# A change to a kernel

A Trainium2 kernel in Tile for eight cores. Each change is traced through the code before it is run; then its result is given, and at the end why.

## The inputs

From the reference program:

~~~python
D_MODEL = 1024
BATCH = 1
SEQ = 256
DEPTH = 1
HEAD_DIM = 64
RWKV_HEADS = 8
RWKV_WIDTH = RWKV_HEADS * HEAD_DIM
DECAY_LORA = 64
AAA_LORA = 64
GATE_LORA = 128
RWKV_PROJ_WIDTH = 3 * RWKV_WIDTH + DECAY_LORA + AAA_LORA + GATE_LORA
GN_EPS = 64e-5
MOBA_HEADS = 8
MOBA_WIDTH = MOBA_HEADS * HEAD_DIM
MOBA_BLOCK = 256
MOBA_TOP_K = 3
MOBA_Q_CHUNK = 64
IN_WIDTH = RWKV_PROJ_WIDTH + 3 * MOBA_WIDTH + 2 * D_MODEL
N_EXPERTS = 32
EXPERT_TOP_K = 4
D_FF = D_MODEL
SWIGLU_LIMIT = 7.0
SWIGLU_ALPHA = 1.702
RMS_EPS = 1e-5
GATE_NEG = -1e30
kernel_name = "hybrid_rwkv7_moba_moe_adaln_block"
_drawn_inputs = setup_float32
def setup_float32(seed: int = 0) -> dict:
    key = jax.random.key(0)
    ks = jax.random.split(key, 32)
    D, F, E = D_MODEL, D_FF, N_EXPERTS
    nrm = lambda k, shape, s: jax.random.normal(k, shape, jnp.float32) * s
    return {
        "x": nrm(ks[0], (BATCH, SEQ, D), 1.0),
        "c": nrm(ks[1], (BATCH, D), 1.0),
        "w_ada": nrm(ks[2], (D, 6 * D), D ** -0.5),
        "b_ada": nrm(ks[3], (6 * D,), 0.02),
        "norm1_g": 1.0 + nrm(ks[4], (D,), 0.02),
        "w_in": nrm(ks[5], (D, IN_WIDTH), D ** -0.5),
        "rwkv_mu": jax.random.uniform(ks[6], (RWKV_PROJ_WIDTH,), jnp.float32),
        "rwkv_w0": jax.random.uniform(ks[7], (RWKV_WIDTH,), jnp.float32, -6.0, -1.0),
        "rwkv_w2": nrm(ks[8], (DECAY_LORA, RWKV_WIDTH), 0.1 * DECAY_LORA ** -0.5),
        "rwkv_a0": nrm(ks[9], (RWKV_WIDTH,), 0.5),
        "rwkv_a2": nrm(ks[10], (AAA_LORA, RWKV_WIDTH), 0.1 * AAA_LORA ** -0.5),
        "rwkv_g2": nrm(ks[11], (GATE_LORA, RWKV_WIDTH), GATE_LORA ** -0.5),
        "rwkv_k_k": 0.85 + nrm(ks[12], (RWKV_WIDTH,), 0.02),
        "rwkv_k_a": 1.0 + nrm(ks[13], (RWKV_WIDTH,), 0.02),
        "rwkv_r_k": nrm(ks[14], (RWKV_HEADS, HEAD_DIM), 0.1),
        "rwkv_ln_w": 1.0 + nrm(ks[15], (RWKV_WIDTH,), 0.02),
        "rwkv_ln_b": nrm(ks[16], (RWKV_WIDTH,), 0.02),
        "w_branch_a": nrm(ks[17], (RWKV_WIDTH, D), RWKV_WIDTH ** -0.5),
        "w_branch_b": nrm(ks[18], (MOBA_WIDTH, D), MOBA_WIDTH ** -0.5),
        "w_out": nrm(ks[19], (D, D), D ** -0.5),
        "norm2_g": 1.0 + nrm(ks[20], (D,), 0.02),
        "router_w": nrm(ks[21], (D, E), D ** -0.5),
        "router_b": nrm(ks[22], (E,), 0.01),
        "exp_w_gate": nrm(ks[23], (E, D, F), D ** -0.5),
        "exp_b_gate": nrm(ks[24], (E, F), 0.02),
        "exp_w_up": nrm(ks[25], (E, D, F), D ** -0.5),
        "exp_b_up": nrm(ks[26], (E, F), 0.02),
        "exp_w_down": nrm(ks[27], (E, F, D), F ** -0.5),
        "exp_b_down": nrm(ks[28], (E, D), 0.02),
        "normf_g": 1.0 + nrm(ks[29], (D,), 0.02),
    }
def setup_float32(seed=0):
    import zlib
    import numpy as np
    out = dict(_drawn_inputs(seed))
    spreads = {}
    factors = {'rwkv_w2': 3.357,
     'rwkv_ln_w': 10.514,
     'rwkv_ln_b': 11.446,
     'router_b': 9.14,
     'exp_b_gate': 8.0,
     'exp_b_up': 21.741,
     'exp_b_down': 8.0,
     'normf_g': 26.751,
     'norm2_g': 4.015}
    for name, (base, spread) in spreads.items():
        noise = np.random.default_rng([zlib.crc32(name.encode()), seed]).standard_normal(out[name].shape)
        drawn = base * np.exp(spread * noise) if base else spread * noise
        out[name] = __import__('jax').numpy.asarray(drawn.astype(out[name].dtype))
    for name, factor in factors.items():
        out[name] = (out[name] * factor).astype(out[name].dtype)
    return out
def setup_inputs():
    return {k: jnp.asarray(v).astype(jnp.bfloat16) for k, v in setup_float32(0).items()}
~~~

## The kernel

This version passes the check below. Parts that the changes do not touch are left out, as marked.

~~~python
import math
from concourse import mybir
import concourse.bass as bass
AX = ("core_a", "core_b", "hbm")
BF = mybir.dt.bfloat16
F32 = mybir.dt.float32
OP = mybir.AluOpType
ACTF = mybir.ActivationFunctionType
AXL = mybir.AxisListType
CAP = 96
C2 = 80
RING = 24
WA, WB = 1, 2
EXTRA = 5
DEPTH = 3
GATE1, GATE2, GATE3 = 11, 13, 16
NEG = -1.0e30
RD = mybir.dt.float32r
FH = mybir.dt.float16
def input_shard_spec():
    return {
        "w_ada": (None, AX),
# ... lines 23 to 45 left out
def kernel(tc, ins, outs):
    nc = tc.nc
    out = outs[0]
    ENG = mybir.EngineType
    SYNC = mybir.DependencyInfo(mybir.DependencyClass.Sync, mybir.DependencyReason.DATA)
    V, S, G, T = nc.vector, nc.scalar, nc.gpsimd, nc.tensor
# ... lines 52 to 56 left out
    ):
        cnt = [0]
        cur = [ap_]
        def sb(shape, dt, name=None, pool=None):
            cnt[0] += 1
            return (pool or cur[0]).tile(shape, dt, name=name or f"t{cnt[0]}")
        def ps(shape=(128, 512), dt=F32):
            cnt[0] += 1
            return pp.tile(list(shape), dt, name=f"p{cnt[0]}", tag="bank")
# ... lines 66 to 80 left out
        ) as cc:
            def gather(i, dst, src):
                inc = cc.remote_dma_broadcast_einops(
                    dst, src, remote_sem=cc.sems[i], repeat="R p f -> S p R f"
                )
                cc.wait_inc(cc.sems[i], inc, acquire=[dst])
# ... lines 87 to 94 left out
            def after(op, prev):
                tc.add_manual_dep(op.ins, prev.ins.name, SYNC, reason="order")
                return op
            def load(dst, src, depth=DEPTH):
                d = nc.sync.dma_start(out=dst, in_=src)
                if len(chain) >= depth:
                    tc.add_manual_dep(d.ins, chain[-depth].ins.name, SYNC, reason="pace")
                chain.append(d)
                return d
            dum = sb([1, 2], F32, "dum", cp)
# ... lines 105 to 127 left out
            def load_w(dcol, scol, n):
                return load(w_in[:, :, dcol : dcol + n], wi[:, :, scol], depth=DEPTH + 2)
# ... lines 130 to 146 left out
            load(w_out[:], ins["w_out"].rearrange("(k p) d -> p k d", p=128), DEPTH + 2)
            wq = {}
            wload = []
            order = [(nm, e) for e in range(4) for nm in ("exp_w_gate", "exp_w_up")]
            order += [("exp_w_down", e) for e in range(4)]
            order = [(nm, e, q) for nm, e in order for q in range(4)]
            def load_experts(i0, i1):
                for i in range(i0, i1):
# ... lines 155 to 158 left out
                    else:
                        t = rp.tile([128, 2, 1024], BF, name=f"w_{nm[4:]}_{e}_{q}", tag="wr")
                    if i == len(order) - 1:
                        for cs in (slice(0, 512), slice(512, 1024)):
                            wload.append(load(t[:, :, cs], src[:, 2 * q : 2 * q + 2, cs]))
                    elif i in (GATE1, GATE2, GATE3):
                        half[i] = load(t[:, 0], src[:, 2 * q])
                        for g, op in gates:
                            if i > g:
                                after(half[i], op)
                        wload.append(load(t[:, 1], src[:, 2 * q + 1]))
                    else:
                        wload.append(load(t[:], src[:, 2 * q : 2 * q + 2, :], DEPTH + (i < 4)))
                    wq[nm[4:], e, q] = t
                    for g, op in gates:
                        if i >= g:
# ... lines 175 to 182 left out
            def tri(dst, src, op, base, cm, pat, fill=0.0):
                G.affine_select(
                    out=dst, in_=src, pattern=pat, compare_op=op, fill=fill, base=base,
                    channel_multiplier=cm,
                )
# ... lines 188 to 208 left out
            def blockdiag(dst, src, b):
                nb = 128 // b
                d3 = dst.rearrange("p (n c) -> p n c", n=nb)
                s3 = src.rearrange("p (n c) -> p n c", n=nb)
                tri(d3, s3, OP.is_ge, 0, 1, [[-b, nb], [0, b]])
                tri(d3, d3, OP.is_ge, b - 1, -1, [[b, nb], [0, b]])
# ... lines 215 to 235 left out
            G.memset(onesf[:], 1.0)
            pw_ = ps()
            def warm(n, w=512, prev=None):
                for j in range(n):
                    op = T.matmul(pw_[:, 0:w], ident[:], wz[:, 0:w], start=True, stop=True)
                    if prev is not None:
                        after(op, prev)
# ... lines 243 to 254 left out
            for k in range(8):
# ... lines 256 to 261 left out
                for b in range(6):
                    T.matmul(
                        pm[:, 2 * b : 2 * b + 2], w_ada[:, k, b * 128 : (b + 1) * 128], scb[:, k],
                        start=(k == 0 and b == 0), stop=(k == 7), skip_group_check=True,
                    )
                if k in (1, 3, 5, 7):
                    warm(2 if k < 7 else 9)
            mod = sb([128, 6], F32)
            V.tensor_reduce(out=mod[:], in_=pm[:, 0:12].rearrange("p (b h) -> p b h", h=2), axis=AXL.X, op=OP.add)
# ... lines 271 to 274 left out
            def rstd_of(dst, ss, n, eps, eng=None):
                ts_ops.append(V.tensor_scalar(out=dst, in0=ss, scalar1=1.0 / n, scalar2=eps, op0=OP.mult, op1=OP.add))
                return G.tensor_tensor(out=dst, in0=dst, in1=nhalf[:, 0 : dst.shape[1]], op=OP.pow)
            ss1 = sb([128, 2], F32)
# ... lines 279 to 318 left out
            for k in (0, 2, 1, 3, 4, 6, 5, 7):
                if k // 2 % 2 == 0:
                    ht_op = V.tensor_scalar(out=hT[:, k, 2:258], in0=pt[k // 2][:, k % 2], scalar1=G1[:, k : k + 1],
                                    scalar2=sh1[:, k : k + 1], op0=OP.mult, op1=OP.add)
                else:
                    S.activation(out=hT[:, k, 2:258], in_=pt[k // 2][:, k % 2], func=ACTF.Identity,
                                 scale=G1[:, k : k + 1], bias=sh1[:, k : k + 1])
# ... lines 326 to 339 left out
            def proj(j, prev=None):
                p = ps((128, 258))
                for k in range(8):
                    op = T.matmul(p[:], w_in[:, k, j * 128 : (j + 1) * 128], hT[:, k], start=(k == 0), stop=(k == 7))
                    if k == 0 and prev is not None:
                        after(op, prev)
                pop[j] = op
                return p
            def shift(p, j, dt=RD, prev=None):
                q = mid.tile([128, 256], F32, name="q", bufs=2)
                o = sb([128, 256], dt)
                q_op = S.activation(out=q[:], in_=p[:, 2:258], func=ACTF.Identity, scale=omu[:, j : j + 1])
                s_op = V.scalar_tensor_tensor(out=o[:], in0=p[:, 1:257], scalar=prm[:, j : j + 1], in1=q[:], op0=OP.mult,
                                              op1=OP.add)
                if prev is not None:
                    after(q_op, prev[0])
                    after(s_op, prev[1])
                return o
# ... lines 358 to 367 left out
            qA = mid.tile([128, 256], F32, name="q", bufs=2)
# ... lines 369 to 420 left out
            AR = sb([64, 2, 2, 128], RD)
# ... lines 422 to 442 left out
            for c in range(2):
# ... lines 444 to 447 left out
                T.matmul(pN[:], AR[:, c, 0], bt[:, c], start=True, stop=True)
                pMs.append(pM)
                pNs.append(pN)
            for c in range(2):
                pM_op = T.matmul(pMs[c][:, 1], kt[:, c], AR[:, c].rearrange("p a t -> p (a t)"), start=True, stop=True)
            for c in range(2):
                x0 = mid.tile([128, 3, 128], FH, name="xnl", bufs=4)
                V.tensor_tensor(out=x0[:, 0], in0=pMs[c][:, 0, 0:128], in1=mxn[:, 0], op=OP.mult)
                nx_op = V.tensor_tensor(out=x0[:, 1], in0=pNs[c][:], in1=mxn[:, 1], op=OP.mult)
                after(G.tensor_tensor(out=x0[:, 2], in0=x0[:, 0], in1=ident[:], op=OP.add), ar1_op)
                X0.append(x0)
            for c in range(2):
                nf = sb([128, 128], F32)
                S.activation(out=nf[:], in_=pNs[c][:], func=ACTF.Copy)
                no = sb([128, 128], FH)
                G.tensor_tensor(out=no[:], in0=nf[:], in1=loff[:], op=OP.mult)
                No.append(no)
            def evac(c, dst, src):
                if c == 0:
                    return V.tensor_copy(out=dst, in_=src)
                return S.activation(out=dst, in_=src, func=ACTF.Copy)
            mm = lambda o, l, r_: T.matmul(o, l, r_, start=True, stop=True)
            def mmacc(o, base, l, r_):
                T.matmul(o, ident[:], base, start=True, stop=False)
                return T.matmul(o, l, r_, start=False, stop=True)
            eop = {}
            def rnd(fn, w, name):
                outs_ = []
                for c in range(2):
                    wc = w[c] if isinstance(w, tuple) else w
                    p = ps((128, wc))
                    fn(c, p)
                    o = mid.tile([128, 384], FH, name=name, bufs=4)
                    eop[len(eop)] = evac(c, o[:, 0:wc], p[:])
                    outs_.append(o)
                return outs_
            P0, P1, P2 = slice(0, 128), slice(128, 256), slice(256, 384)
            X0 = [x[:].rearrange("p a t -> p (a t)") for x in X0]
            def sq(A, c, p):
                mm(p[:, P0], A[c][:, P1], A[c][:, P0])
                return mm(p[:, P1], A[c][:, P0], A[c][:, P1])
            pes = []
            A1 = rnd(lambda c, p: pes.append(sq(X0, c, p)), 256, "xnl")
            a1_pe = pes[-1]
            rk = sb([64, 256], RD)
# ... lines 493 to 500 left out
            vt = sb([128, 2, 128], FH, "vt")
            S.activation(out=vt[:], in_=pv[:], func=ACTF.Copy)
            vr = lambda c: vt[:, c, 0:64]
            lng = sb([128, 2, 64], F32)
# ... lines 505 to 508 left out
            bkT = sb([128, 2, 64], BF)
            S.activation(out=bkT[:], in_=pbk[:], func=ACTF.Copy)
            def lev2(c, p):
                mmacc(p[:, P2], X0[c][:, P2], A1[c][:, P1], X0[c][:, P2])
                sq(A1, c, p)
            A2 = rnd(lev2, 384, "xnl")
            def lev3(c, p):
                mmacc(p[:, P0], A2[c][:, P2], A2[c][:, P1], A2[c][:, P2])
                mm(p[:, P1], A2[c][:, P0], A2[c][:, P1])
            A3 = rnd(lev3, 256, "xnl")
            for c in range(2):
# ... lines 520 to 522 left out
                after(mt_op, eop[2 + 2 * c])
                MT.append(mt)
            Dt = rnd(lambda c, p: mmacc(p[:], A3[c][:, P0], A3[c][:, P1], A3[c][:, P0]), 128, "xnl")
            mx = sb([128, 2], F32)
# ... lines 527 to 541 left out
            Z = []
            for c in range(2):
# ... lines 544 to 547 left out
                z = sb([128, 128], FH)
                z_op = S.activation(out=z[:, 0 : 64 + 64 * c], in_=pz[:, 0 : 64 + 64 * c], func=ACTF.Copy)
                Z.append(z)
            U_op = z_op
            zw = (64, 128)
            ZW = (slice(256, 320), slice(256, 384))
            def lev5(c, p):
                mm(p[:, P0], No[c][:], Dt[c][:, P0])
                mm(p[:, P1], Dt[c][:, P0], No[c][:])
                mm(p[:, ZW[c]], Dt[c][:, P0], Z[c][:, 0 : zw[c]])
            B1 = rnd(lev5, (320, 384), "xnl")
            def lev6(c, p):
                mmacc(p[:, ZW[c]], B1[c][:, ZW[c]], B1[c][:, P0], B1[c][:, ZW[c]])
                sq(B1, c, p)
# ... lines 562 to 573 left out
            pT = sb([128, 3, 128], FH)
            S.activation(out=pT[:], in_=pP[:], func=ACTF.Copy)
            VS = (slice(128, 192), slice(128, 256))
            l7_pe = []
            def lev7(c, p):
                mmacc(p[:, VS[c]], B2[c][:, ZW[c]], B2[c][:, P0], B2[c][:, ZW[c]])
                l7_pe.append(mm(p[:, P0], B2[c][:, P1], B2[c][:, P0]))
            B3 = rnd(lev7, (192, 256), "xnl")
            xg = shift(pE, 4, F32, (ex_op, eop[8]))
# ... lines 583 to 591 left out
            gbt = sb([128, 2, 66], F32)
            S.activation(out=gbt[:], in_=pgb[:], func=ACTF.Copy)
            u_pe = []
            U = rnd(lambda c, p: u_pe.append(mmacc(p[:], B3[c][:, VS[c]], B3[c][:, P0], B3[c][:, VS[c]])), zw, "xnl")
            pO = ps((128, 256))
            po_ops = [T.matmul(pO[64:128, 0:128], vt[:, 0, 64:128], pT[:, 0], start=True, stop=True)]
            po_ops.append(T.matmul(pO[64:128, 128:256], vt[:, 0, 64:128], pT[:, 1], start=True, stop=False))
            T.matmul(pO[64:128, 128:256], vt[:, 1, 64:128], pT[:, 2], start=False, stop=True)
            YP = sb([128, 256], FH, "YP")
            for op in po_ops:
                after(op, u_pe[-1])
            S.activation(out=YP[64:128], in_=pO[64:128], func=ACTF.Copy)
            gather(1, yb_all, YP[64:128])
            gb_ = gbt[:, :, 0:64]
# ... lines 606 to 621 left out
            for c in range(2):
# ... lines 623 to 625 left out
                if c == 1:
                    py_op = T.matmul(py[:], qs[:], st[:], start=False, stop=True)
                pys.append(py)
            ba = sb([128, 2, 2], F32)
            for c in range(2):
# ... lines 631 to 635 left out
            for c in range(2):
                yn = sb([128, 64], F32)
                after(V.scalar_tensor_tensor(out=yn[:], in0=pys[c][:], scalar=ba[:, c, 0:1], in1=lng[:, c], op0=OP.subtract,
                                             op1=OP.mult), rv_op)
                yns.append(yn)
            for c in range(2):
                ya = sb([128, 64], FH)
# ... lines 643 to 658 left out
            xTs = sb([128, 256], BF, "xTs", ap_)
            S.activation(out=xTs[:], in_=pxt[:].rearrange("p i f -> p (i f)"), func=ACTF.Copy)
            plp = ps((1, 32))
            after(T.matmul(plp[:], sh2o[:], rw[:], start=True, stop=True), pbB_op)
# ... lines 663 to 685 left out
            for d in wload[GATE1:]:
                after(d, yp_op)
            gates.append((GATE1, yp_op))
            mid_g.__exit__(None, None, None)
            early_g.__exit__(None, None, None)
# ... lines 691 to 704 left out
                mT_op = V.tensor_tensor(out=mT[:], in0=mA[:], in1=mB[:, ts_], op=OP.add)
                gather((2, 13)[c], m_all[c][:], mT[:])
            pg1 = ps((128, 2, 128))
            for j in range(2):
                pg1_op = T.matmul(pg1[:, j], g1b[:, j : j + 1].broadcast_to([128, 128]), ident[:], start=True, stop=True)
                after(pg1_op, pbB_op)
            gg = sb([128, 2, 128], F32, "gg", ap_)
            S.activation(out=gg[:], in_=pg1[:], func=ACTF.Copy)
            g1bc, g2c = gg[:, 0], gg[:, 1]
            g2bc = sb([128, 1024], F32, "g2bc", ap_)
            for h in range(2):
                pg2 = ps()
                for k in range(4):
                    pg2_op = T.matmul(pg2[:, k * 128 : (k + 1) * 128],
                             mb[:, 16 + h * 4 + k : 17 + h * 4 + k].broadcast_to([128, 128]), ident[:], start=True, stop=True)
                    after(pg2_op, pbB_op)
                S.activation(out=g2bc[:, h * 512 : (h + 1) * 512], in_=pg2[:], func=ACTF.Copy)
            lbs = sb([1, 32], RD, "lbs", ap_)
            lbr = sb([1, 32], F32, "lbr", ap_)
            after(V.tensor_reduce(out=lbr[:], in_=lb_all[:].rearrange("p r e -> p e r"), axis=AXL.X, op=OP.add), mT_op)
            V.tensor_tensor(out=lbs[:], in0=lbr[:], in1=rb[:], op=OP.add)
            plb = ps((128, 32))
            after(T.matmul(plb[:], onesw[:], lbs[:], start=True, stop=True), pg2_op)
            lbias = sb([128, 32], F32, "lbias", ap_)
            V.tensor_copy(out=lbias[:], in_=plb[:])
            warm(WB, prev=pg2_op)
            for d in wload[GATE2:]:
                after(d, mT_op)
            gates.append((GATE2, mT_op))
            x1T = sb([128, 256], RD)
            sqT = sb([128, 256], RD)
            pl = ps((128, 2, 34))
            pX = [ps((128, 128)) for _ in range(2)]
            for i in range(2):
                ts_ = slice(i * 128, (i + 1) * 128)
                pXT = ps((128, 128))
                for k in range(8):
                    pXT_op = T.matmul(pXT[:], w_out[:, k], m_all[i][:, k], start=(k == 0), stop=(k == 7))
                V.scalar_tensor_tensor(out=x1T[:, ts_], in0=pXT[:], scalar=own[:, 0:1], in1=xTs[:, ts_], op0=OP.mult,
                                       op1=OP.add)
                S.activation(out=sqT[:, ts_], in_=x1T[:, ts_].bitcast(F32), func=ACTF.Square)
            def resid(i, k0, k1, prev):
                for k in range(k0, k1):
                    op = T.matmul(pX[i][:], m_all[i][:, k], w_out[:, k], start=(k == 0), stop=(k == 7))
                    after(op, prev)
                return op
            def logits(i, prev):
                ts_ = slice(i * 128, (i + 1) * 128)
                op = T.matmul(pl[:, i, 0:32], x1T[:, ts_], rwo[:], start=True, stop=True)
                after(op, prev)
                op = T.matmul(pl[:, i, 32:34], sqT[:, ts_], onesr[:, 0:2], start=True, stop=True)
                return after(op, prev)
            px_op = logits(0, pXT_op)
            px_op = resid(0, 0, 5, px_op)
            px_op = logits(1, px_op)
            px_op = resid(0, 5, 8, px_op)
            pX_op = resid(1, 0, 8, px_op)
            stt_ = sb([128, 66], F32, "stt")
            stt_op = V.tensor_copy(out=stt_[:].rearrange("p (i f) -> p i f", i=2), in_=pl[:, :, 0:33])
            warm(11, prev=pX_op)
            gather(3, st_all[:], stt_[:])
            after(half[GATE3], stt_op)
            x1 = sb([128, 2, 128], RD, "x1")
            xs = sb([128, 256], FH, "xs")
            for i in range(2):
                V.tensor_tensor(out=x1[:, i], in0=pX[i][:], in1=g1bc, op=OP.mult)
                V.tensor_tensor(out=x1[:, i], in0=x1[:, i].bitcast(F32), in1=xsl[:, i], op=OP.add)
                xs_op = V.tensor_tensor(out=xs[:, i * 128 : (i + 1) * 128], in0=x1[:, i].bitcast(F32), in1=g2c, op=OP.mult)
            gather(4, xs_all[:], xs[:])
            for d in wload[GATE3:]:
                after(d, xs_op)
            gates.append((GATE3, xs_op))
            load_experts(RING, len(order))
            sts = sb([128, 66], F32)
            stv = st_all[:].rearrange("p r (i f) -> p i f r", i=2)
            V.tensor_reduce(out=sts[:, 64:66], in_=stv[:, :, 32], axis=AXL.X, op=OP.add)
            rs2 = sb([128, 2], F32)
            rs2_op = rstd_of(rs2[:], sts[:, 64:66], 1024.0, 1e-5)
            sts_op = V.tensor_reduce(out=sts[:, 0:64].rearrange("p (i f) -> p i f", i=2), in_=stv[:, :, 0:32], axis=AXL.X, op=OP.add)
            after(sts_op, ts_ops[-1])
            lg = sb([128, 2, 32], F32)
            t8 = sb([128, 2, 8], F32)
            mo = sb([128, 2, 4], BF)
            for i in range(2):
                V.scalar_tensor_tensor(out=lg[:, i], in0=sts[:, i * 32 : (i + 1) * 32], scalar=rs2[:, i : i + 1],
                                       in1=lbias[:], op0=OP.mult, op1=OP.add)
                V.max(out=t8[:, i], in_=lg[:, i])
                V.tensor_scalar(out=mo[:, i], in0=lg[:, i, bass.ds(vpid * 4, 4)], scalar1=t8[:, i, 3:4], scalar2=None,
                                op0=OP.is_ge)
            pp_ = ps((128, 3, 4))
            T.matmul(pp_[:, 0], su, mo[:, 0], start=True, stop=True)
            T.matmul(pp_[:, 1], ones[:], mo[:, 0], start=True, stop=False)
            pp_op = T.matmul(pp_[:, 1], su, mo[:, 1], start=False, stop=True)
            T.matmul(pp_[:, 2], ones[:], mo[:, 0], start=True, stop=False)
            pc_op = T.matmul(pp_[:, 2], ones[:], mo[:, 1], start=False, stop=True)
            after(pc_op, pp_op)
            warm(2, prev=pp_op)
            pos = sb([128, 2, 4], F32)
            V.scalar_tensor_tensor(out=pos[:], in0=pp_[:, 0:2], scalar=1.0, in1=mo[:], op0=OP.add, op1=OP.mult)
            gs0 = rot.tile([128, 2, CAP], BF, name="gs")
            for i in range(2):
                gs_op = V.tensor_scalar(out=gs0[:, i], in0=iot[:], scalar1=pos[:, i, 0:1], scalar2=rs2[:, i : i + 1],
                                        op0=OP.is_equal, op1=OP.mult)
            hid, wsc = [], []
            ysl = sb([97, 4, 1024], BF, "ysl")
            nc.sync.dma_start(out=ysl[96:97], in_=ins["exp_b_down"][:, :].unsqueeze(0))
            def dispatch(e):
                gs = gs0 if e == 0 else rot.tile([128, 2, CAP], BF, name="gs")
                for i in range(2 if e else 0):
                    V.tensor_scalar(out=gs[:, i], in0=iot[:], scalar1=pos[:, i, e : e + 1], scalar2=rs2[:, i : i + 1],
                                    op0=OP.is_equal, op1=OP.mult)
                hs = rot.tile([128, 8, CAP], BF, name="hs")
                for h in range(2):
                    ph = ps((128, 4, CAP))
                    for k in range(4):
                        r = h * 4 + k
                        for i in range(2):
                            T.matmul(ph[:, k], xs_all[:, r, i * 128 : (i + 1) * 128], gs[:, i], start=(i == 0), stop=(i == 1))
                    n = 2 if e == 0 and h else 4
                    op = V.tensor_tensor(out=hs[:, h * 4 : h * 4 + n], in0=ph[:, 0:n],
                                         in1=sh2[:, h * 4 : h * 4 + n].unsqueeze(2).broadcast_to([128, n, CAP]), op=OP.add)
                    for k in range(n, 4):
                        S.activation(out=hs[:, h * 4 + k], in_=ph[:, k], func=ACTF.Identity,
                                     bias=sh2[:, h * 4 + k : h * 4 + k + 1])
                return hs, op
            hs_next, hs_op = dispatch(0)
            ovc = [sb([1, 4], F32) for _ in range(2)]
            after(V.tensor_scalar(out=ovc[0][:], in0=pp_[0:1, 2], scalar1=float(CAP), scalar2=None, op0=OP.is_gt), hs_op)
            V.scalar_tensor_tensor(out=ovc[1][:], in0=pp_[0:1, 2], scalar=float(CAP + C2), in1=ovc[0][:], op0=OP.is_gt, op1=OP.add)
            ovn = sb([1, 5], mybir.dt.int32)
            G.tensor_copy(out=ovn[:, 0:4], in_=ovc[1][:])
            V.tensor_reduce(out=ovn[:, 4:5], in_=ovc[0][:], axis=AXL.X, op=OP.max)
            nm0 = sb([128, 2], F32)
            after(V.tensor_scalar(out=nm0[:], in0=t8[:, :, 0], scalar1=-1.0, scalar2=None, op0=OP.mult), hs_op)
            cmb = sb([128, 2, 32], F32)
            co = sb([128, 2, 4], F32)
            es = sb([128, 2], F32)
            for i in range(2):
                el = sb([128, 32], F32)
                S.activation(out=el[:], in_=lg[:, i], func=ACTF.Exp, bias=nm0[:, i : i + 1])
                V.scalar_tensor_tensor(out=cmb[:, i], in0=lg[:, i], scalar=t8[:, i, 3:4], in1=el[:], op0=OP.is_ge,
                                       op1=OP.mult, accum_out=es[:, i : i + 1])
            V.reciprocal(out=es[:], in_=es[:])
            for i in range(2):
                V.tensor_scalar(out=co[:, i], in0=cmb[:, i, bass.ds(vpid * 4, 4)], scalar1=es[:, i : i + 1], scalar2=None,
                                op0=OP.mult)
            ch = sb([128, 2, 4], F32)
            V.tensor_scalar(out=ch[:], in0=co[:], scalar1=0.5, scalar2=None, op0=OP.mult)
            for e in range(4):
                if e == 1:
                    more = nc.values_load(ovn[0:1, 4:5], engines=(ENG.PE, ENG.Activation, ENG.DVE, ENG.SP, ENG.Pool), min_val=0,
                                          max_val=1, skip_runtime_bounds_check_because="a comparison's result is 0 or 1")
                hs = hs_next
                gt = rot.tile([128, 8, CAP], BF, name="gt")
                th = rot.tile([128, 8, CAP], BF, name="th")
                uu = rot.tile([128, 8, CAP], BF, name="uu")
                hd = sb([128, 8, CAP], BF)
                for h in range(2):
                    if h == 1 and e < 3:
                        hs_next, _ = dispatch(e + 1)
                    fl = slice(h * 4, h * 4 + 4)
                    for nm in ("w_gate", "w_up"):
                        pg = ps((128, 4, CAP))
                        for f in range(4):
                            F0 = (h * 4 + f) * 128
                            for k in range(8):
                                T.matmul(pg[:, f], wq[nm, e, k // 2][:, k % 2, F0 : F0 + 128], hs[:, k],
                                         start=(k == 0), stop=(k == 7))
                        for f in range(4):
                            j = e * 8 + h * 4 + f
                            if nm == "w_gate":
                                V.tensor_scalar(out=gt[:, h * 4 + f], in0=pg[:, f], scalar1=bT[:, j : j + 1], scalar2=7.0,
                                                op0=OP.add, op1=OP.min)
                            else:
                                S.activation(out=uu[:, h * 4 + f], in_=pg[:, f], func=ACTF.Identity, bias=bT[:, 32 + j : 33 + j])
                        if nm == "w_gate":
                            S.activation(out=th[:, fl], in_=gt[:, fl], func=ACTF.Tanh, scale=0.851)
                    V.scalar_tensor_tensor(out=th[:, fl], in0=th[:, fl], scalar=1.0, in1=gt[:, fl], op0=OP.add, op1=OP.mult)
                    V.tensor_scalar(out=uu[:, fl], in0=uu[:, fl], scalar1=8.0, scalar2=-6.0, op0=OP.min, op1=OP.max)
                    V.tensor_tensor(out=hd[:, fl], in0=uu[:, fl], in1=th[:, fl], op=OP.mult)
                hid.append(hd)
                g2s = rot.tile([128, 2, CAP + 1], BF, name="g2s")
                G.tensor_copy(out=g2s[:, :, CAP : CAP + 1], in_=co[:, :, e : e + 1])
                for i in range(2):
                    G.tensor_scalar(out=g2s[:, i, 0:CAP], in0=iot[:], scalar1=pos[:, i, e : e + 1], scalar2=ch[:, i, e : e + 1],
                                    op0=OP.is_equal, op1=OP.mult)
                pw = ps((CAP + 1, 256), BF)
                for i in range(2):
                    T.transpose(pw[:, i * 128 : (i + 1) * 128], g2s[:, i], ident[:])
                ws = sb([CAP + 1, 256], BF)
                S.activation(out=ws[:], in_=pw[:], func=ACTF.Copy)
                wsc.append(ws)
            g2h = rot.tile([128, 8, CAP], BF, name="uu")[:].rearrange("p k c -> p (k c)")[0:CAP, 0:512].rearrange("p (h c) -> p h c", h=2)
            G.tensor_copy(out=g2h, in_=g2bc[0:CAP].rearrange("p (h c) -> p h c", h=2)[:, :, 256:512])
            brow = G.tensor_tensor(out=ysl[96:97], in0=ysl[96:97],
                                   in1=g2bc[96:97].unsqueeze(1).broadcast_to([1, 4, 1024]), op=OP.mult)
            after(brow, rs2_op)
            py4 = [[ps() for _ in range(2)] for _ in range(2)]
            pa = [sb([128, 1024], BF, f"pa{i}") for i in range(2)]
            def down(pd, e, steps, prev=None):
                for k, h in steps:
                    op = T.matmul(pd[h][:], hid[e][:, k], wq["w_down", e, k // 2][:, k % 2, h * 512 : (h + 1) * 512],
                                  start=(k == 0), stop=(k == 7))
                    if prev is not None:
                        after(op, prev)
                return op
            def scale(pd, e, h, n=512):
                for c in range(0, 512, n):
                    cs = slice(h * 512 + c, h * 512 + c + n)
                    op = V.tensor_tensor(out=ysl[0:CAP, e, cs], in0=pd[h][:, c : c + n], in1=g2bc[0:CAP, cs], op=OP.mult)
                return op
            def scatter(e, h, n=512, prev=None):
                for c in range(0, 512, n):
                    for i in range(2):
                        op = T.matmul(py4[i][h][:, c : c + n], wsc[e][:, i * 128 : (i + 1) * 128],
                                      ysl[:, e, h * 512 + c : h * 512 + c + n], start=(e == 0),
                                      stop=True, skip_group_check=True)
                        if prev is not None:
                            after(op, prev)
                return op
            def overflow():
                flat = lambda nm: rot.tile([128, 8, CAP], BF, name=nm)[:].rearrange("p k c -> p (k c)")
                with tc.For_i(0, 4) as e:
                    ex = bass.ds(e, 1)
                    npass = nc.values_load(ovn[0:1, ex], engines=(ENG.PE, ENG.Activation, ENG.DVE, ENG.SP, ENG.Pool), min_val=0,
                                           max_val=2, skip_runtime_bounds_check_because="a sum of two comparisons")
                    with tc.For_i(0, npass) as c:
                        wt = {}
                        for nm in ("exp_w_gate", "exp_w_up", "exp_w_down"):
                            for q in range(4):
                                t = rp.tile([128, 2, 1024], BF, name=f"o_{nm[4:]}_{q}", tag="wr")
                                src = ins[nm][ex].rearrange("a (k p) f -> p (a k) f", p=128)
                                nc.sync.dma_start(out=t[:], in_=src[:, 2 * q : 2 * q + 2, :])
                                wt[nm, q] = t
                        br = rp.tile([128, 2, 1024], BF, name="o_br", tag="wr")
                        for n_, nm in enumerate(("exp_b_gate", "exp_b_up")):
                            nc.sync.dma_start(out=br[0:1, n_], in_=ins[nm][ex])
                        V.tensor_scalar(out=ovp[:], in0=pos[:, :, ex].rearrange("p i a -> p (i a)"),
                                        scalar1=off[:, bass.ds(c, 1)], scalar2=None, op0=OP.add)
                        gs = rot.tile([128, 2, CAP], BF, name="gs")[:, :, 0:C2]
                        for i in range(2):
                            V.tensor_scalar(out=gs[:, i], in0=iot[:, 0:C2], scalar1=ovp[:, i : i + 1], scalar2=rs2[:, i : i + 1],
                                            op0=OP.is_equal, op1=OP.mult)
                        hs = rot.tile([128, 8, CAP], BF, name="hs")[:, :, 0:C2]
                        for h in range(2):
                            ph = ps((128, 4, C2))
                            for r in range(4):
                                for i in range(2):
                                    T.matmul(ph[:, r], xs_all[:, h * 4 + r, i * 128 : (i + 1) * 128], gs[:, i],
                                             start=(i == 0), stop=(i == 1))
                            V.tensor_tensor(out=hs[:, h * 4 : h * 4 + 4], in0=ph[:],
                                            in1=sh2[:, h * 4 : h * 4 + 4].unsqueeze(2).broadcast_to([128, 4, C2]), op=OP.add)
                        hd = hid[0][:, :, 0:C2]
                        for h in range(2):
                            hc = slice(h * 512, (h + 1) * 512)
                            pg = [ps((C2, 512)) for _ in range(2)]
                            for n_, nm in enumerate(("exp_w_gate", "exp_w_up")):
                                for k in range(8):
                                    T.matmul(pg[n_][:], hs[:, k], wt[nm, k // 2][:, k % 2, hc], start=(k == 0), stop=False)
                                T.matmul(pg[n_][:], ones[0:1, 0:C2], br[0:1, n_, hc], start=False, stop=True)
                            g_, t_, u_ = (flat(nm)[0:C2, 0:512] for nm in ("gt", "th", "uu"))
                            V.tensor_scalar(out=g_, in0=pg[0][:], scalar1=7.0, scalar2=None, op0=OP.min)
                            V.tensor_scalar(out=u_, in0=pg[1][:], scalar1=7.0, scalar2=-7.0, op0=OP.min, op1=OP.max)
                            S.activation(out=t_, in_=g_, func=ACTF.Tanh, scale=0.851)
                            V.scalar_tensor_tensor(out=t_, in0=t_, scalar=1.0, in1=g_, op0=OP.add, op1=OP.mult)
                            V.scalar_tensor_tensor(out=u_, in0=u_, scalar=1.0, in1=t_, op0=OP.add, op1=OP.mult)
                            pt = ps((128, 4, C2), BF)
                            for f in range(4):
                                T.transpose(pt[:, f], u_[:, f * 128 : (f + 1) * 128], ident[0:C2, 0:C2])
                            V.tensor_copy(out=hd[:, h * 4 : h * 4 + 4], in_=pt[:])
                        g2s = rot.tile([128, 2, CAP + 1], BF, name="g2s")[:, :, 0:C2]
                        for i in range(2):
                            V.tensor_scalar(out=g2s[:, i], in0=iot[:, 0:C2], scalar1=ovp[:, i : i + 1],
                                            scalar2=ch[:, i, ex], op0=OP.is_equal, op1=OP.mult)
                        pw = ps((C2, 256), BF)
                        for i in range(2):
                            T.transpose(pw[:, i * 128 : (i + 1) * 128], g2s[:, i], ident[:])
                        ws = flat("hs")[0:C2, 0:256]
                        V.tensor_copy(out=ws, in_=pw[:])
                        yo = ysl[0:C2, 0]
                        for h in range(2):
                            hc = slice(h * 512, (h + 1) * 512)
                            pd = ps((C2, 512))
                            for k in range(8):
                                T.matmul(pd[:], hd[:, k], wt["exp_w_down", k // 2][:, k % 2, hc], start=(k == 0), stop=(k == 7))
                            V.tensor_tensor(out=yo[:, hc], in0=pd[:], in1=g2bc[0:C2, hc], op=OP.mult)
                            for i in range(2):
                                T.matmul(py4[i][h][:], ws[:, i * 128 : (i + 1) * 128], yo[:, hc], start=False, stop=True,
                                         skip_group_check=True)
                for i in range(2):
                    for h in range(2):
                        dst = pa[i][:, h * 512 : (h + 1) * 512]
                        if i == 0:
                            S.activation(out=dst, in_=py4[i][h][:], func=ACTF.Copy)
                        else:
                            V.tensor_copy(out=dst, in_=py4[i][h][:])
            def scatter1(e, i, h, prev):
                hc = slice(h * 512, (h + 1) * 512)
                op = T.matmul(py4[i][h][:], wsc[e][:, i * 128 : (i + 1) * 128], ysl[:, e, hc], start=(e == 0), stop=True,
                              skip_group_check=True)
                return after(op, prev)
            ih3 = [[(0, 0), (1, 0), (0, 1), (1, 1)], [], [], []]
            ih = [[(0, 0)], [(1, 0), (0, 1)], [(1, 1)], []]
            kh = [(k, h) for k in range(8) for h in range(2)]
            for e in range(4):
                pd = [ps((CAP, 512)) for _ in range(2)]
                op = None
                for q in range(4):
                    steps = kh[4 * q : 4 * q + 4]
                    if e == 3 and q == 3:
                        steps = [(6, 0), (7, 0), (6, 1), (7, 1)]
                    op = down(pd, e, steps, op)
                    for i, h in (ih if e < 3 else ih3)[q] if e else ():
                        op = scatter1(e - 1, i, h, op)
                if e < 3:
                    scale(pd, e, 0)
                    scale(pd, e, 1)
            def evac(h, n):
                for c in range(0, 512, n):
                    S.activation(out=pa[0][:, h * 512 + c : h * 512 + c + n], in_=py4[0][h][:, c : c + n], func=ACTF.Copy)
                after(V.tensor_copy(out=pa[1][:, h * 512 : (h + 1) * 512], in_=py4[1][h][:]), sc_op)
            pdc = [rot.tile([128, 8, CAP], BF, name=nm)[:].rearrange("p k c -> p (k c)") for nm in ("gt", "th")]
            for h in range(2):
                cs = slice(h * 512, h * 512 + 256)
                c2 = slice(h * 512 + 256, h * 512 + 512)
                S.activation(out=pdc[h][0:CAP, 0:256], in_=pd[h][:, 256:512], func=ACTF.Copy)
                V.tensor_tensor(out=ysl[0:CAP, 3, cs], in0=pd[h][:, 0:256], in1=g2bc[0:CAP, cs], op=OP.mult)
                sc_op = V.tensor_tensor(out=ysl[0:CAP, 3, c2], in0=pdc[h][0:CAP, 0:256], in1=g2h[:, h], op=OP.mult)
            op = scatter(3, 0, 256, op)
            evac(0, 512)
            op = scatter(3, 1, 256, op)
            evac(1, 256)
            warm(3, prev=op)
            with tc.If(more > 0):
                overflow()
            psums = []
            for i in range(2):
                psums.append(ps((128, 128)))
                x1_op = T.matmul(psums[i][:], identr[:], x1[:, i], start=True, stop=False)
            for i in range(2):
                inc = cc.remote_dma_broadcast_einops(pb[i][:], pa[i][:].rearrange("p (s d) -> p s d", s=8),
                                                     remote_sem=cc.sems[5 + i], rearrange="R P S F -> S P R F")
                cc.wait_inc(cc.sems[5 + i], inc, acquire=[pb[i][:]])
            for i in range(2):
                for r in range(8):
                    T.matmul(psums[i][:], ident[:], pb[i][:, r], start=False, stop=(r == 7))
                pss2 = sb([128, 2], F32)
                G.memset(pss2[:, 1:2], 0.0)
                S.activation(out=junk[:, 0:128], in_=psums[i][:], func=ACTF.Square, accum_out=pss2[:, 0:1])
                gather(9 + i, fst[i][:], pss2[:])
                po = sb([128, 128], BF)
                po_op = V.tensor_tensor(out=po[:], in0=psums[i][:], in1=nfg, op=OP.mult)
                gather(7 + i, fin[i][:], po[:])
            for i in range(2):
                fss = sb([128, 1], F32)
                op = V.tensor_reduce(out=fss[:], in_=fst[i][:, :, 0:1].rearrange("p r f -> p f r"), axis=AXL.X, op=OP.add)
                if i:
                    after(op, o_op)
                rs3 = sb([128, 1], F32)
                after(rstd_of(rs3[:], fss[:], 1024.0, 1e-5), po_op)
                o_sb = sb([128, 8, 128], BF)
                n = (4, 6)[i]
                o_op = V.tensor_scalar(out=o_sb[:, 0:n], in0=fin[i][:, 0:n], scalar1=rs3[:], scalar2=None, op0=OP.mult)
                S.activation(out=o_sb[:, n:8], in_=fin[i][:, n:8], func=ACTF.Identity, scale=rs3[:])
                nc.sync.dma_start(out=out[0, i * 128 : (i + 1) * 128, :], in_=o_sb[:].rearrange("p r d -> p (r d)"))
            rot_g.__exit__(None, None, None)
            late.__exit__(None, None, None)
~~~

## The check

Each version is built for the chip and then run in the instruction-level simulator with its race detector on. The run must end, and the outputs must be finite and agree with the reference within bounds. A version can fail by a data race, a semaphore race, a deadlock, NaN or inf, wrong values, a read of memory that it has not written, or a refusal by the build. The simulator fills memory that was never written with NaN and refuses most reads of bytes that still belong to an earlier tile. Tile gives a tile its slot at its first write; tiles of one tag take their slots in the order in which the code first writes them, while other ready work may be reordered; a deadlock over slots is found when the kernel is built.

## Change 1, to the kernel above

~~~diff
--- before.py
+++ after.py
@@ -902,8 +902,9 @@
             py4 = [[ps() for _ in range(2)] for _ in range(2)]
             pa = [sb([128, 1024], BF, f"pa{i}") for i in range(2)]
             def down(pd, e, steps, prev=None):
+                n = 1024 // len(pd)
                 for k, h in steps:
-                    op = T.matmul(pd[h][:], hid[e][:, k], wq["w_down", e, k // 2][:, k % 2, h * 512 : (h + 1) * 512],
+                    op = T.matmul(pd[h][:], hid[e][:, k], wq["w_down", e, k // 2][:, k % 2, h * n : (h + 1) * n],
                                   start=(k == 0), stop=(k == 7))
                     if prev is not None:
                         after(op, prev)
@@ -1007,12 +1008,15 @@
             ih = [[(0, 0)], [(1, 0), (0, 1)], [(1, 1)], []]
             kh = [(k, h) for k in range(8) for h in range(2)]
             for e in range(4):
-                pd = [ps((CAP, 512)) for _ in range(2)]
+                nh = 4 if e == 3 else 2
+                pd = [ps((CAP, 1024 // nh)) for _ in range(min(nh, 3))]
+                if e == 3:
+                    pd.append(pw_[0:CAP, 0:256])
                 op = None
                 for q in range(4):
                     steps = kh[4 * q : 4 * q + 4]
-                    if e == 3 and q == 3:
-                        steps = [(6, 0), (7, 0), (6, 1), (7, 1)]
+                    if e == 3:
+                        steps = [(k, c) for c in range(4) for k in (2 * q, 2 * q + 1)]
                     op = down(pd, e, steps, op)
                     for i, h in (ih if e < 3 else ih3)[q] if e else ():
                         op = scatter1(e - 1, i, h, op)
@@ -1027,8 +1031,8 @@
             for h in range(2):
                 cs = slice(h * 512, h * 512 + 256)
                 c2 = slice(h * 512 + 256, h * 512 + 512)
-                S.activation(out=pdc[h][0:CAP, 0:256], in_=pd[h][:, 256:512], func=ACTF.Copy)
-                V.tensor_tensor(out=ysl[0:CAP, 3, cs], in0=pd[h][:, 0:256], in1=g2bc[0:CAP, cs], op=OP.mult)
+                S.activation(out=pdc[h][0:CAP, 0:256], in_=pd[2 * h + 1][:], func=ACTF.Copy)
+                V.tensor_tensor(out=ysl[0:CAP, 3, cs], in0=pd[2 * h][:], in1=g2bc[0:CAP, cs], op=OP.mult)
                 sc_op = V.tensor_tensor(out=ysl[0:CAP, 3, c2], in0=pdc[h][0:CAP, 0:256], in1=g2h[:, h], op=OP.mult)
             op = scatter(3, 0, 256, op)
             evac(0, 512)
~~~

### Trace

1. Hunks in order.
 - `down` gains `n = 1024 // len(pd)` and slices `wq["w_down", e, k // 2]` by `h * n`. It touches the moving operand's columns only.
 - The `for e` loop gives expert 3 four quarter outputs: three `ps((CAP, 256))` tiles of tag "bank" and one slice `pw_[0:CAP, 0:256]` of the warm-up bank. Its `steps` become `(k, c)` pairs.
 - The tail reads `pd[2 * h + 1][:]` on ScalarE and `pd[2 * h][:]` on VectorE instead of the two halves of `pd[h]`. SBUF tiles, semaphores and collectives stay as they were.

2. Shapes and columns in `down`. For e = 0, 1, 2, `nh = 2`, `min(nh, 3) = 2`, and `1024 // 2 = 512`. Nothing is appended, `len(pd) = 2`, `n = 512`, so the slice is the former one. For e = 3, `nh = 4`, three tiles of [96, 256] are made, the append gives length 4, and `n = 256`. Quarter c reads columns c*256 to c*256+255: 0–255, 256–511, 512–767, 768–1023. The stationary operand `hid[3][:, k]` is [128, 96], and the output is [96, 256] fp32, 1 KiB per partition, inside one 2 KiB bank. M, K and N are legal for TensorE.

3. Does every quarter get all eight k terms, with the start first? At q = 0, steps are (0,0),(1,0),(0,1),(1,1),(0,2),(1,2),(0,3),(1,3). At q = 1, k is 2 and 3 for each c; at q = 2, 4 and 5; at q = 3, 6 and 7. Each quarter sees k = 0..7 once and in ascending order. `start=(k == 0)` fires once per quarter and `stop=(k == 7)` once. The `prev` chain places each q group after the last matmul of the preceding group or scatter; q = 0 has `op = None`. The chain points backward in program order only.

4. Four accumulation groups are now open together. Could one start clear another's bits? The Trainium skill's PSUM page says a first matmul clears the written bits over the whole 2 KiB bank on the quadrants it writes, and that two groups open at once in one bank and quadrant cannot both start with such a first matmul. Each `ps` tile is padded to a bank, and `pw_` is another bank. The only occupants are quarter 0, 1, 2 in their own banks and quarter 3 in the bank of `pw_`. The interleaved `scatter1(2, ...)` writes go to `py4`, four further banks. No clear crosses.

5. Does anything else write the bank of `pw_` while quarter 3 is open? The writers printed are `warm` calls. The one before is `warm(2, prev=pp_op)`, and the next in program order is `warm(3, prev=op)` after both scatters. Earlier warm matmuls are write-after-write predecessors on TensorE, whose matmuls the Trainium skill's tensor-engine page says start and complete in program order. The first quarter-3 matmul has k = 0 and start set, so stale sums and bits from warm-ups are overwritten over [0:96, 0:256]. Only these bytes are read later. Columns 256–511 and partitions 96–127 are never read through `pd[3]`.

6. The later `warm(3, prev=op)` overwrites quarter 3: is the ScalarE read done by then? The reader is `S.activation(out=pdc[1][0:CAP, 0:256], in_=pd[3][:], ...)`. `sc_op` for h = 1 reads `pdc[1]`, writes `ysl[0:CAP, 3, 768:1024]`, `scatter(3, 1, 256, op)` reads that, and its last matmul is the `prev` of the warm-ups. The final chunk at c = 256 is precisely that region. The chain of true dependencies orders read before write, besides the write-after-read edge on `pw_` itself. No race and no bank conflict here.

7. Bank slots, where the demand grows. The pool's depth is in an omitted line; PSUM has 8 banks. During expert 3, `pw_` holds one slot until `warm(3)`, `py4` holds four since expert 1, which leaves three of eight. Expert 2's `pd` holds two of these. First writes in order: quarter 0 takes the free slot; quarter 1 needs `pd[0]` of expert 2 released; quarter 2 needs `pd[1]` of it released.
 - Those releases depend on `scale(pd, 2, 0)` and `scale(pd, 2, 1)`, VectorE instructions placed before expert 3's work, depending on expert 2's downs and `g2bc` only. They need nothing from expert 3.
 - Are other bank tiles still live? `pp_` was last read by `ovc`; the experts' `pg`, `ph`, `pw` are evacuated within their loop; `pl`, `pX`, `plb`, `pg2` are all copied or consumed before. Three suffice exactly: 1 + 4 + 3 = 8.
 - The reuse of `pw_` for the fourth quarter is what keeps the count at eight. A fourth `ps` tile would have exceeded it.

8. Slots after expert 3. Inside `overflow()`, `py4` holds four, and `pw_` and the quarters are done before the `If`, so four banks serve `ph`, `pg`, `pt`, `pw`, `pd`, as formerly. `psums` then needs two, after the quarters and `pw_` are released. No new waiter precedes its releaser.

9. Tail columns. For h = 0: `pd[1]` (columns 256–511) goes to `pdc[0]`, and `pd[0]` times `g2bc[0:CAP, 0:256]` goes to `ysl` 0–255; `sc_op` uses `g2h[:, 0]`, which holds `g2bc` columns 256–511. For h = 1: `pd[3]` is 768–1023 with `g2h[:, 1]`, and `pd[2]` is 512–767 with `g2bc[0:CAP, 512:768]`. Each product meets its own gate. VectorE takes one PSUM input only, and ScalarE writes bf16 to SBUF, both legal.

10. Concurrent tail reads: ScalarE on `pd[2h+1]` and VectorE on `pd[2h]` are in distinct banks now, where the old form shared one bank. The Trainium skill's PSUM page reports different banks run clean.

11. Weight arrival. The last load of ("exp_w_down", 3, 3) is split at column 512. Quarters 0 and 1 read the first half, 2 and 3 the second; each read carries its dependency on the load. Every w_down tile still has its readers in the same expert, and the ring order is unchanged.

12. `pd[3]` is an access pattern and not a tile; is `pd[h][:]` legal on it? Patterns are indexed elsewhere, for example `hs[:, :, 0:C2]` followed by `hs[:, k]` in `overflow`, so indexing a pattern with a slice is defined. `scale`, which indexes `pd[h][:, c : c + n]`, runs only for `e < 3` with 512-wide tiles.

13. Weighing. No fault followed from the printed lines. The riskiest new access is the accumulation in the bank of `pw_`; it is closed by `start=(k == 0)` in front and `warm(3, prev=op)` behind. The residual risk is the exact fit of eight banks, whose pool depth is not printed. The forecast is that the build succeeds and the values agree.

Verdict before the run: it passes the check (chance of passing: 88 in 100).

### Result

The version passed the check.

## Why change 1 passed

A near version deadlocked:

~~~text
concourse.bass_interp.DeadlockException: Deadlock detected!
Tile p297_1963 (needed by I-1970, InstMatmult from kernel.py::907) is waiting for a slot of tag 'bank' of pool 'ps' (bufs=8); all of that tag's slots are held by p282_1886, p283_1887, p284_1888, p285_1889, p294_1960, p295_1961, p296_1962, p44_276.
If the tiles on a line above must be live at the same time, raise bufs= for their tag or give some of them another tag.
Core 0, ins I-1971, InstMatmult from kernel.py::907 deadlocked waiting for instruction I-1970, InstMatmult from kernel.py::907 to start in instruction I-1971
[cut]
~~~

From that version to this one:

~~~diff
--- before.py
+++ after.py
@@ -1010,5 +1010,7 @@
             for e in range(4):
                 nh = 4 if e == 3 else 2
-                pd = [ps((CAP, 1024 // nh)) for _ in range(nh)]
+                pd = [ps((CAP, 1024 // nh)) for _ in range(min(nh, 3))]
+                if e == 3:
+                    pd.append(pw_[0:CAP, 0:256])
                 op = None
                 for q in range(4):
~~~

The tight place is the eight slots of tag 'bank'. At expert 3, `pw_` holds one, because `warm(3, prev=op)` still writes it after `op = scatter(3, 1, 256, op)`. The four `py4` tiles are held from expert 1's `scatter1` calls until they are copied out. Three slots remain, and `scale(pd, 2, 0)` and `scale(pd, 2, 1)` free expert 2's two without needing expert 3.

Four outputs need a fourth bank. The near version took it with `for _ in range(nh)`. Its message says p297 waits while p282 to p285, p294 to p296 and p44 hold all slots of `bufs=8`; counting the tiles that the code makes from `py4` on gives `py4` for p282 to p285, the quarters for p294 to p297, and by elimination `pw_` for p44. None can be released first: the three quarters' own later matmuls, the scatters and the last `warm` all come after the first matmul of the fourth quarter.

`range(min(nh, 3))` with `pd.append(pw_[0:CAP, 0:256])` puts that quarter in a bank already held. The count stays at 1 + 4 + 3 = 8. The slot rule is stated under "The check", and the message names the slots and their holders.

The values hold as well. `start=(k == 0)` overwrites what `warm` left. As step 4 says, such a start clears written bits for the whole bank on the quadrants written, and each quarter has its own bank. The later `warm(3, prev=op)` follows the last read of quarter 3 through `pdc[1]`, `ysl` and the scatter.

The trace in hindsight. The forecast was right. Step 7 decided it: "1 + 4 + 3 = 8", and "A fourth `ps` tile would have exceeded it", which is just what the near version's message shows. Step 7 rested on a guess that the pool has 8 slots, since its line is left out; the message's `bufs=8` settles that doubt, which step 13 left open. Step 12's doubt about indexing `pd[3]` as a pattern is settled by the pass. Steps 5 and 6 closed the reuse of `pw_` by TensorE's order and the start flag in front and by true dependencies behind, and the pass agrees in the simulator. Nothing was run on a chip.

To carry over. When a change splits a PSUM output into more tiles of one tag, count the tiles live at that point against the tag's slots, including a scratch bank that a later write keeps held. If that scratch bank is reused, check that its first matmul starts afresh and that its next writer follows the last read.
